# A change to a kernel

A Trainium2 kernel in Tile. Each change is traced through the code before it is run; then its result is given, and at the end why.

## The inputs

From the reference program:

~~~python
D_MODEL = 1024
BATCH = 1
SEQ = 256
DEPTH = 2
D_MIX = D_MODEL
GLA_HEADS = 4
GLA_DK = 64
GLA_DV = 128
GLA_QK = GLA_HEADS * GLA_DK
GLA_WIDTH = GLA_HEADS * GLA_DV
GLA_LOWRANK = 16
GLA_TAU = 16.0
GLA_CHUNK = 64
SSD_HEADS = 8
SSD_HEADDIM = 64
SSD_WIDTH = SSD_HEADS * SSD_HEADDIM
SSD_GROUPS = 2
SSD_STATE = 64
SSD_BC = SSD_GROUPS * SSD_STATE
SSD_CONV = 4
SSD_CONV_DIM = SSD_WIDTH + 2 * SSD_BC
SSD_CHUNK = 128
D_FF = 3584
N_EXPERTS = 8
TOP_K = 2
EPS = 1e-6
IN_SIZES = (GLA_QK, GLA_QK, GLA_WIDTH, GLA_WIDTH, GLA_LOWRANK,
            SSD_WIDTH, SSD_WIDTH, SSD_BC, SSD_BC, SSD_HEADS)
IN_SPLITS = [int(s) for s in np.cumsum(IN_SIZES)[:-1]]
D_IN_PROJ = int(sum(IN_SIZES))
kernel_name = "hybrid_gla_ssd_adaln_moe_trunk"
~~~

The reference program's inputs, by name, type and shape:

~~~text
x: float32 [1, 256, 1024]
c: float32 [1, 1024]
ada_w: float32 [2, 1024, 6144]
ada_b: float32 [2, 6144]
norm1_w: float32 [2, 1024]
w_in: float32 [2, 1024, 2840]
gla_a_w: float32 [2, 16, 256]
gla_a_b: float32 [2, 256]
gla_norm_w: float32 [2, 128]
conv_w: float32 [2, 4, 768]
conv_b: float32 [2, 768]
dt_bias: float32 [2, 8]
a_log: float32 [2, 8]
d_skip: float32 [2, 8]
ssd_norm_w: float32 [2, 512]
w_out: float32 [2, 1024, 1024]
norm2_w: float32 [2, 1024]
ffn_w_gate: float32 [1, 1024, 3584]
ffn_w_up: float32 [1, 1024, 3584]
ffn_w_down: float32 [1, 3584, 1024]
router_w: float32 [1, 1024, 8]
moe_w_gate: float32 [1, 8, 1024, 3584]
moe_w_up: float32 [1, 8, 1024, 3584]
moe_w_down: float32 [1, 8, 3584, 1024]
final_norm_w: float32 [1024]
~~~

## The kernel

This version passes the check below. Parts that the changes do not touch are left out, as marked.

~~~python
from collections import deque
from contextlib import ExitStack
import concourse.bass as bass
import concourse.tile as tile
from concourse import mybir
from concourse._compat import with_exitstack
F = mybir.dt.float32
R = mybir.dt.float32r
BF = mybir.dt.bfloat16
I32 = mybir.dt.int32
U32 = mybir.dt.uint32
AF = mybir.ActivationFunctionType
OP = mybir.AluOpType
AX = mybir.AxisListType
P = 128
D = 1024
DK = D // P
NL = 2
FF = 3584
FC = 512
NFC = FF // FC
NE = 8
EPS = 1e-6
RAW = 6
NH = 4
def dram(ap, offset, dims):
    return bass.AP(tensor=ap.tensor, offset=ap.offset + offset, ap=dims)
@with_exitstack
def trunk(ctx: ExitStack, tc: tile.TileContext, a: dict, out: bass.AP):
    nc = tc.nc
    pe, dve, act, pool, sp = nc.tensor, nc.vector, nc.scalar, nc.gpsimd, nc.sync
    const = ctx.enter_context(tc.tile_pool(name="const", bufs=1))
    wpool = ctx.enter_context(tc.tile_pool(name="wpool", bufs=NH))
    main = ctx.enter_context(tc.tile_pool(name="main", bufs=1))
    psum = ctx.enter_context(tc.tile_pool(name="psum", bufs=1, space=bass.MemoryType.PSUM))
    ctx.enter_context(tc.manual_schedule())
    uid = [0]
    def nm(s):
        uid[0] += 1
        return f"{s}_{uid[0]}"
    def ps_mm():
        return psum.tile([P, 512], F, name=nm("mm"), tag="mm", bufs=3)
    def ps_t():
        return psum.tile([P, 512], F, name=nm("pt"), tag="t", bufs=1)
    turn = [0]
    def ps_y(tag):
        return psum.tile([P, 512], F, name=nm("y"), tag=f"y{tag}", bufs=2)
    def ps_pair():
        turn[0] ^= 1
        return [ps_y(turn[0]), ps_y(turn[0])]
    def halves_of(t):
        return slice(t * P, (t + 1) * P)
    plan = []
    state = {"dma": 0, "next": 0, "part": None, "out": 0, "hold": False}
    extra, taken = [], {}
    raws, ready, later, sums = {}, deque(), deque(), deque()
    def w_item(view, shape):
        plan.append(("w", view, shape))
    def ada_item(l, j, i):
        plan.append(("ada", (l, j, i), [2, D]))
    def big(tag, shape, dt=F):
        return main.tile([P] + shape, dt, name=nm(tag), tag=tag)
    def lend(*tags):
        extra.extend(tags)
        pump()
    def pump():
        n = sum(1 for i in raws if i >= state["next"])
        while n < RAW + len(extra) and state["dma"] < len(plan):
            i = state["dma"]
            kind, what, shape = plan[i]
            state["dma"] += 1
            if kind == "bar":
                continue
            if kind == "ada":
                l, j, k = what
                view = a["ada_w"][l, k * 256:(k + 1) * 256, j * D:(j + 1) * D].rearrange("(k p) n -> p k n", p=P)
            elif kind == "adah":
                l, j, hf, k = what
                c0 = j * D + hf * 512
                view = a["ada_w"][l, k * 512:(k + 1) * 512, c0:c0 + 512].rearrange("(k p) n -> p k n", p=P)
            else:
                view = what
            if sum(1 for k in raws if taken.get(k) is None) < RAW:
                taken[i] = None
                r = wpool.tile([P] + shape, F, name=nm("raw"), tag="raw", bufs=RAW)
            else:
                taken[i] = next(g for g in extra if g not in [taken[k] for k in raws])
                r = big(taken[i], shape)
            if i == 1:
                load_x()
            if i > 8 and late:
                late.popleft()()
            sp.dma_start(r, view)
            raws[i] = r
            n += 1
    def split_half(r, shape, i):
        n = shape[0] // 2
        src = r[:, i * n:(i + 1) * n]
        h = wpool.tile([P, n] + shape[1:], R, name=nm("wh"), tag="wh", bufs=NH)
        act.activation(h, src, AF.Copy)
        lo = wpool.tile([P, n] + shape[1:], R, name=nm("wl"), tag="wl", bufs=NH)
        dve.tensor_tensor(lo, src, h.bitcast(F), op=OP.subtract)
        return i * n, n, h, lo
    def fill(limit=99):
        while limit and state["out"] < NH and state["next"] < len(plan):
            i = state["next"]
            kind, what, shape = plan[i]
            if kind == "bar":
                return
            r = raws[i]
            if kind == "w":
                if state["part"] is None:
                    ready.append(split_half(r, shape, 0))
                    state["part"] = 1
                    state["out"] += 1
                    limit -= 1
                    continue
                ready.append(split_half(r, shape, 1))
                state["part"] = None
                state["out"] += 1
                limit -= 1
            elif kind == "ada":
                ada_sum(*what, r)
            else:
                ada_half_sum(*what, r)
            state["next"] += 1
            del raws[i]
            pump()
    def pass_bar(limit=99):
        assert plan[state["next"]][0] == "bar"
        state["next"] += 1
        pump()
        fill(limit)
    def w_next():
        return ready.popleft()
    def w_done(n=1):
        state["out"] -= n
        if later:
            later.popleft()()
        if not state["hold"]:
            fill()
    first = main.tile([P, 512], F, name="first", tag="rt", bufs=2)
    prow, brow, c_rows, jp = first[:102, 0:P], first[:96, P:256], first[:DK, 256:384], first[:, 384:512].bitcast(I32)
    sp.dma_start(c_rows, a["c"].rearrange("b (k p) -> (b k) p", p=P))
    x = main.tile([P, 2, D], F, name="x")
    pool.iota(jp, pattern=[[1, P]], base=0, channel_multiplier=-1)
    ident = const.tile([P, P], F, name="ident")
    dve.tensor_scalar(ident, jp, 0.0, None, op0=OP.is_equal)
    mhalf = const.tile([P, 8], F, name="mhalf")
    pool.memset(mhalf, -0.5)
    ones = const.tile([P, 1], F, name="ones")
    pool.memset(ones, 1.0)
    dtb = const.tile([P, 3, NL, 8], F, name="dtb")
    gaw = const.tile([25, NL, 256], F, name="gaw")
    pool.memset(gaw, 0.0)
    rw = const.tile([P, DK, NE], F, name="rw")
    sw = const.tile([P, NL, DK, 24], F, name="sw")
    def load_x():
        for t in range(2):
            sp.dma_start(x[:, t, :], a["x"][0, t * P:(t + 1) * P, :])
    def small_loads():
        act.dma_start(brow, a["ada_b"].rearrange("l (s p) -> (l s) p", p=P))
        r0 = 0
        for name, n in (("norm1_w", 16), ("norm2_w", 16), ("gla_norm_w", 2), ("ssd_norm_w", 8), ("conv_b", 12)):
            act.dma_start(prow[r0:r0 + n, :], a[name].rearrange("l (k p) -> (l k) p", p=P))
            r0 += n
        act.dma_start(prow[r0:r0 + 48, :], a["conv_w"].rearrange("l w (k p) -> (l w k) p", p=P))
    small_loads()
    late = deque()
    def load_late(dst, src):
        late.append(lambda: sp.dma_start(dst, src))
    def load_sw(l):
        load_late(sw[:, l, :, 0:16], a["w_in"][l, :, 1536:1552].rearrange("(k p) n -> p k n", p=P))
        load_late(sw[:, l, :, 16:24], a["w_in"][l, :, 2832:2840].rearrange("(k p) n -> p k n", p=P))
    load_sw(0)
    for i, name in enumerate(("dt_bias", "a_log", "d_skip")):
        load_late(dtb[:, i], dram(a[name], 0, [[0, P], [8, NL], [1, 8]]))
    load_late(gaw[0:16], a["gla_a_w"].rearrange("l r d -> r l d"))
    load_late(gaw[24:25], a["gla_a_b"].rearrange("l (o d) -> o l d", o=1))
    load_sw(1)
    load_late(rw, a["router_w"][0].rearrange("(k p) e -> p k e", p=P))
    s_col = const.tile([P, DK], F, name="s_col")
    negA = const.tile([P, NL, 8], F, name="negA")
    pcol = const.tile([P, 102], F, name="pcol")
    bcol = const.tile([P, 2, 6, DK], F, name="bcol")
    mods = const.tile([P, NL, 6, DK], F, name="mods")
    msum = const.tile([P, NL, 6, DK], F, name="msum")
    pt = ps_t()
    pe.transpose(pt[:, :DK], c_rows, ident[:DK, :DK])
    act.activation(s_col, pt[:, :DK], AF.Silu)
    tri = const.tile([P, P], F, name="tri")
    dve.tensor_scalar(tri, jp, 0.0, None, op0=OP.is_ge)
    btri = const.tile([P, P], F, name="btri")
    dve.tensor_scalar(btri, jp, 0.0, 1.0 / 16.0, op0=OP.is_ge, op1=OP.mult)
    dve.memset(btri[0:64, 64:128], 0.0)
    bmask = btri.bitcast(I32)
    def pc(base, l, per, k):
        i = base + l * per + k
        return pcol[:, i:i + 1]
    def make_cols():
        p = ps_mm()
        pe.transpose(p[:, :102], prow, ident[:102, :102])
        pe.transpose(p[:, 128:224], brow, ident[:96, :96])
        act.activation(pcol, p[:, :102], AF.Copy)
        act.activation(bcol.rearrange("p l j k -> p (l j k)"), p[:, 128:224], AF.Copy)
    wide = {}
    accs = big("ada", [2, 2, 512])
    n_acc = [0]
    def ada_acc():
        n_acc[0] ^= 1
        return accs[:, n_acc[0]]
    def mult_add(acc, w, k):
        if k == 0:
            dve.tensor_scalar(acc, w, s_col[:, k:k + 1], None, op0=OP.mult)
        else:
            dve.scalar_tensor_tensor(acc, w, s_col[:, k:k + 1], acc, op0=OP.mult, op1=OP.add)
    def ada_cols(l, j, hf):
        ks = slice(4 * hf, 4 * hf + 4)
        p = ps_t()
        for k in range(4):
            pe.transpose(p[:, k * P:(k + 1) * P], wide[l, j][:, hf, k * P:(k + 1) * P], ident)
        junk = main.tile([P, 512], F, name=nm("rt"), tag="rt", bufs=2)
        for k in range(4):
            act.activation(junk[:, k * P:(k + 1) * P], p[:, k * P:(k + 1) * P], AF.Copy,
                           accum_out=msum[:, l, j, 4 * hf + k:4 * hf + k + 1])
        dve.tensor_tensor(mods[:, l, j, ks], msum[:, l, j, ks], bcol[:, l, j, ks], op=OP.add)
    def ada_half_sum(l, j, hf, i, r):
        if (l, j) not in wide:
            wide[l, j] = ada_acc()
        for kk in range(4):
            mult_add(wide[l, j][:, hf], r[:, kk], 4 * i + kk)
    def ada_half_cols(l, hf):
        ks = slice(4 * hf, 4 * hf + 4)
        p = ps_t()
        for j in (1, 0):
            for k in range(4):
                pe.matmul(p[:, 4 * j + k:4 * j + k + 1], wide[l, j][:, hf, k * P:(k + 1) * P], ones,
                          start=True, stop=True)
        dve.tensor_tensor(mods[:, l, 0:2, ks], p[:, 0:8].rearrange("p (j k) -> p j k", j=2), bcol[:, l, 0:2, ks],
                          op=OP.add)
    def ada_sum(l, j, i, r):
        if i == 0:
            ada_need(l, j - 2)
            wide[l, j] = ada_acc()
        acc = wide[l, j].rearrange("p h n -> p (h n)")
        for kk in range(2):
            mult_add(acc, r[:, kk], 2 * i + kk)
        if i == 3:
            sums.append(6 * l + j)
            later.extend([lambda: None] * 4)
            later.append(lambda: ada_cols(l, j, 0))
            later.append(lambda: (ada_cols(l, j, 1), sums.popleft()))
    def ada_need(l, j):
        while sums and sums[0] <= 6 * l + j:
            later.popleft()()
    def mm3(ps, xh, xl, wh, wl, start, stop):
        pe.matmul(ps, xh, wh, start=start, stop=False)
        pe.matmul(ps, xl, wh, start=False, stop=False)
        pe.matmul(ps, xh, wl, start=False, stop=stop)
    def row_bcast(col):
        row = main.tile([P, D], F, name=nm("row"), tag="row", bufs=1)
        for hf in range(2):
            p = ps_mm()
            for k in range(4):
                kk = hf * 4 + k
                pe.matmul(p[:, k * P:(k + 1) * P], col[:, kk:kk + 1].to_broadcast([P, P]), ident,
                          start=True, stop=True)
            act.activation(row[:, hf * 512:(hf + 1) * 512], p, AF.Copy)
        return row
    def rstd(ss, n, width):
        r = main.tile([P, n], F, name=nm("rs"), tag="rs", bufs=4)
        dve.tensor_scalar(r, ss, 1.0 / width, EPS, op0=OP.mult, op1=OP.add)
        pool.tensor_tensor(r, r, mhalf[:, 0:n], op=OP.pow)
        return r
    def row_stats(t):
        work = main.tile([P, 640], F, name=nm("xn"), tag="xn", bufs=2)
        ss = main.tile([P, 2], F, name=nm("ss"), tag="ss", bufs=2)
        def sq(hf):
            act.activation(work[:, P:], x[:, t, hf * 512:(hf + 1) * 512], AF.Square, accum_out=ss[:, hf:hf + 1])
        def finish():
            r = main.tile([P, 1], F, name=nm("rs"), tag="rs", bufs=4)
            dve.tensor_scalar(r, ss[:, 0:1], 1.0 / D, EPS, op0=OP.mult, op1=OP.add)
            dve.scalar_tensor_tensor(r, ss[:, 1:2], 1.0 / D, r, op0=OP.mult, op1=OP.add)
            pool.tensor_tensor(r, r, mhalf[:, 0:1], op=OP.pow)
            return r
        def diag(r):
            dve.tensor_scalar(work[:, :P], ident, r, None, op0=OP.mult)
            return work[:, :P]
        return sq, finish, diag
    def residual(y, row, t, hf):
        hs = slice(hf * 512, (hf + 1) * 512)
        tmp = main.tile([P, 512], F, name=nm("rt"), tag="rt", bufs=2)
        dve.tensor_tensor(tmp, y[hf], row[:, hs], op=OP.mult)
        dve.tensor_tensor(x[:, t, hs], x[:, t, hs], tmp, op=OP.add)
    def scaled(eng, tmp, src, scale, shift):
        for k in range(len(scale)):
            if eng is act and shift is None:
                act.activation(tmp[:, k], src[:, k], AF.Copy, scale=scale[k])
            elif eng is act:
                act.activation(tmp[:, k], src[:, k], AF.Identity, scale=scale[k], bias=shift[k])
            elif shift is None:
                dve.tensor_scalar(tmp[:, k], src[:, k], scale[k], None, op0=OP.mult)
            else:
                dve.tensor_scalar(tmp[:, k], src[:, k], scale[k], shift[k], op0=OP.mult, op1=OP.add)
    def split_tmp(src, scale):
        return main.tile([P, len(scale), src.shape[-1]], F, name=nm("sct"), tag="rt", bufs=2)
    def split_cols(dst_h, dst_l, src, scale, shift=None):
        tmp = split_tmp(src, scale)
        scaled(act, tmp, src, scale, shift)
        dve.tensor_copy(dst_h, tmp)
        dve.tensor_tensor(dst_l, tmp, dst_h.bitcast(F), op=OP.subtract)
    def split_pair(a0, a1, mid=None):
        tmps = [split_tmp(s_[2], s_[3]) for s_ in (a0, a1)]
        scaled(act, tmps[0], *a0[2:])
        scaled(dve, tmps[1], *a1[2:])
        if mid:
            mid()
        for i in (1, 0):
            act.activation((a0, a1)[i][0], tmps[i], AF.Copy)
        for i in (1, 0):
            dh, dl = (a0, a1)[i][:2]
            dve.tensor_tensor(dl, tmps[i], dh.bitcast(F), op=OP.subtract)
    def new_hT():
        h = main.tile([P, DK, 256], R, name=nm("hTh"), tag="hTh")
        lo = main.tile([P, DK, 256], R, name=nm("hTl"), tag="hTl")
        return h, lo
    def norm_cols(l, base, jsc, hf):
        am = main.tile([P, 4], F, name=nm("amh"), tag="amh", bufs=2)
        b0 = base + l * 8 + 4 * hf
        dve.scalar_tensor_tensor(am, mods[:, l, jsc, 4 * hf:4 * hf + 4], 1.0, pcol[:, b0:b0 + 4],
                                 op0=OP.add, op1=OP.mult)
        return am
    def transpose4(src, hf, p):
        for k in range(4):
            kk = 4 * hf + k
            pe.transpose(p[:, k * P:(k + 1) * P], src[:, kk * P:(kk + 1) * P], ident)
        return p.rearrange("p (k t) -> p k t", k=4)
    def norm_T(t, hf, dg, p):
        for k in range(4):
            kk = 4 * hf + k
            pe.matmul(p[:, k * P:(k + 1) * P], x[:, t, kk * P:(kk + 1) * P], dg, start=True, stop=True)
        return p.rearrange("p (k t) -> p k t", k=4)
    def norm_split(pvs, hT, t, ams, sh):
        ts_ = halves_of(t)
        split_pair(*[(hT[0][:, 4 * hf:4 * hf + 4, ts_], hT[1][:, 4 * hf:4 * hf + 4, ts_], pvs[hf],
                      [ams[hf][:, k:k + 1] for k in range(4)],
                      [sh[:, 4 * hf + k:4 * hf + k + 1] for k in range(4)]) for hf in range(2)])
    def down_part(ys, t, xT, part, first, last, hfs=(0, 1)):
        k, wh, wl = part
        for hf in hfs:
            hs = slice(hf * 512, (hf + 1) * 512)
            mm3(ys[t][hf], xT[0][:, k, halves_of(t)], xT[1][:, k, halves_of(t)], wh[:, 0, hs], wl[:, 0, hs],
                first, last)
    def last_parts(k0s):
        parts = []
        for k0 in k0s:
            for _ in range(2):
                k, n, wh, wl = w_next()
                parts.append((k0 + k, wh, wl))
        return parts
    def handoff(ys, row, xT, k0s, norm, t0_work):
        l, base, jsc, jsh = norm
        parts = last_parts(k0s)
        state["hold"] = True
        sq0, fin0, diag0 = row_stats(0)
        sq1, fin1, diag1 = row_stats(1)
        for hf in range(2):
# ... lines 368 to 376 left out
        for i, part in enumerate(parts):
            down_part(ys, 1, xT, part, False, i == 3, (1,))
            w_done()
            if i == 0:
                fill(1)
            if i == 1:
                pv = [norm_T(0, 0, dg0, ps_t()), norm_T(0, 1, dg0, ps_mm())]
            if i == 0:
                while later:
# ... lines 386 to 390 left out
        residual(ys[1], row, 1, 1)
        fill(1)
        sq1(1)
        r1 = fin1()
        fill(1)
        dg1 = diag1(r1)
        fill(1)
        state["hold"] = False
        pvs = []
# ... lines 400 to 402 left out
    am = const.tile([P, DK], F, name="am")
    rwa = const.tile([P, DK, NE], F, name="rwa")
    cst = const.tile([P, NE], F, name="cst")
    def router_consts():
        dve.scalar_tensor_tensor(am, mods[:, 1, 4], 1.0, pcol[:, 24:32], op0=OP.add, op1=OP.mult)
        dve.tensor_tensor(rwa, rw, am[:, :, None].to_broadcast([P, DK, NE]), op=OP.mult)
        p = ps_t()
        for k in range(DK):
            pe.matmul(p[:, :NE], mods[:, 1, 3, k:k + 1].to_broadcast([P, P]), rw[:, k], start=k == 0, stop=k == 7)
        dve.tensor_copy(cst, p[:, :NE])
    def wview(l, c0, c1, k0, k1):
        return a["w_in"][l, k0 * P:k1 * P, c0:c1].rearrange("(k p) n -> p k n", p=P)
    def tok_part(ps, hT, t, part, base=0):
        k0, n, wh, wl = part
        for k in range(n):
            kk = base + k0 + k
            mm3(ps, hT[0][:, kk, halves_of(t)], hT[1][:, kk, halves_of(t)], wh[:, k], wl[:, k], kk == 0, kk == 7)
    def quarters(pss):
        return [p[:, h * 256:(h + 1) * 256] for p in pss for h in range(2)]
    def col_part(pss, hT, part, base=0, shared=False):
        k0, n, wh, wl = part
        for ct, ps in enumerate(pss):
            cs = slice(ct * P, (ct + 1) * P)
            for k in range(n):
                kk = base + k0 + k
                mm3(ps, wh[:, k, cs], wl[:, k, cs], hT[0][:, kk], hT[1][:, kk],
                    kk == 0 and not (shared and ct % 2), kk == 7 and not (shared and ct % 2 == 0))
    def first_t0(pss, held):
        def go(hT, mid):
            pss.extend([ps_mm(), ps_mm()])
            for i in range(4):
                if i == 3:
                    mid()
                part = w_next()
                held.append(part)
                tok_part(pss[0], hT, 0, part, 4 * (i // 2))
        return go
    def first_rest(pss, held, hT):
        for i, part in enumerate(held):
            tok_part(pss[1], hT, 1, part, 4 * (i // 2))
            w_done()
    def mixer(l, mp, hT, pz, held):
        swh = mp.tile([P, DK, 24], R, name=nm("swh"), tag="swh")
        swl = mp.tile([P, DK, 24], R, name=nm("swl"), tag="swl")
        def small_split():
            act.activation(swh, sw[:, l], AF.Copy)
            dve.tensor_tensor(swl, sw[:, l], swh.bitcast(F), op=OP.subtract)
        def shared_part(pss, base):
            col_part(quarters(pss), hT, w_next(), base, shared=True)
            w_done()
        px, pq = None, []
        if l == 0:
            hT = new_hT()
            def norm_x(i, j, p):
                p = p.rearrange("p (k t) -> p k t", k=2)
                for k in range(2):
                    kk = 4 * i + 2 * j + k
                    for t in range(2):
                        pe.matmul(p[:, k, halves_of(t)], x[:, t, kk * P:(kk + 1) * P], dgs[t], start=True, stop=True)
                return p
            def norm_half(i, pv):
                am = norm_cols(0, 0, 1, i)
                args = []
                for j in range(2):
                    k0 = 4 * i + 2 * j
                    args.append((hT[0][:, k0:k0 + 2], hT[1][:, k0:k0 + 2], pv[j],
                                 [am[:, 2 * j + k:2 * j + k + 1] for k in range(2)],
                                 [mods[:, 0, 0, k0 + k:k0 + k + 1] for k in range(2)]))
                pass_bar(1)
                split_pair(*args)
                fill()
            def z_half(i):
                for _ in range(2):
                    part = w_next()
                    for t in range(2):
                        tok_part(pz[t], hT, t, part, 4 * i)
                    w_done()
            pv = [norm_x(0, j, ps_y(0)) for j in range(2)]
            ada_half_cols(0, 0)
            norm_half(0, pv)
            pz.extend([ps_mm(), ps_mm()])
            z_half(0)
            px = ps_pair()
            shared_part(px, 0)
            small_split()
            shared_part(px, 0)
            pq = ps_pair()
            shared_part(pq, 0)
            shared_part(pq, 0)
            pv = [norm_x(1, 0, ps_mm())]
            ada_half_cols(0, 1)
            pv.append(norm_x(1, 1, ps_t()))
            norm_half(1, pv)
            z_half(1)
        else:
            small_split()
            first_rest(pz, held, hT)
            px = ps_pair()
        psw = ps_t()
        for k in range(DK):
            mm3(psw[:24, :256], swh[:, k], swl[:, k], hT[0][:, k], hT[1][:, k], k == 0, k == 7)
        alrT = mp.tile([25, 256], F, name=nm("alrT"), tag="gm", bufs=1)
        pool.memset(alrT, 1.0)
        sz = mp.tile([P, 2, 512], F, name=nm("sz"), tag="sz")
        for t in range(2):
            act.activation(sz[:, t], pz[t], AF.Silu)
        dve.tensor_copy(alrT[0:24, :], psw[:24, :256])
        xin = big("xm", [2048])[:, :6 * 259].rearrange("p (c t) -> p c t", c=6)
        pool.memset(xin[:, :, 0:3], 0.0)
        kq = big("q4", [2, 4, 256])
        kep, qkT = kq[:, 0], kq[:, 1]
        pool.memset(kep, 0.0)
        qep = mp.tile([P, 2, 3, P], F, name=nm("qep"), tag="qep")
        pool.memset(qep, 0.0)
        att = []
        for t in range(2):
            z_t = mp.tile([P, 4, P], F, name=nm("attm"), tag=f"attm{t}")
            pool.memset(z_t, 0.0)
            att.append(z_t)
        ktt = mp.tile([P, 3, 256], F, name=nm("ktt"), tag="ktt")
        pool.memset(ktt, 0.0)
        s_pad = []
        for c in range(3):
            z_t = mp.tile([P, 4, P], F, name=nm("spad"), tag=f"spad{c}")
            pool.memset(z_t, 0.0)
            s_pad.append(z_t)
        s_ssd = mp.tile([P, 512], F, name=nm("sssd"), tag="sssd")
        pool.memset(s_ssd, 0.0)
        if l:
            shared_part(px, 0)
            shared_part(px, 0)
        shared_part(px, 4)
        p = ps_t()
        for t in range(2):
            pe.transpose(p[:, t * 32:t * 32 + 24], alrT[0:24, halves_of(t)], ident[:24, :24])
        dtt = mp.tile([P, 2, 8], F, name=nm("dtt"), tag="dtt")
        dve.tensor_tensor(dtt, p[:, :64].rearrange("p (t n) -> p t n", t=2)[:, :, 16:24],
                          dtb[:, 0, l][:, None, :].to_broadcast([P, 2, 8]), op=OP.add)
        shared_part(px, 4)
        for j in range(2):
            act.activation(xin[:, 2 * j:2 * j + 2, 3:259], px[j].rearrange("p (c t) -> p c t", c=2), AF.Copy)
        xce = big("xce", [8, 256])
        xc, eb = xce[:, 0:6], xce[:, 6:8]
        cb, cw = 42, 54
        def conv(ct):
            def w_(j):
                return pcol[:, cw + l * 24 + j * 6 + ct:cw + l * 24 + j * 6 + ct + 1]
            act.activation(xc[:, ct], xin[:, ct, 0:256], AF.Identity, scale=w_(0), bias=pc(cb, l, 6, ct))
            for j in range(1, 4):
                dve.scalar_tensor_tensor(xc[:, ct], xin[:, ct, j:j + 256], w_(j), xc[:, ct], op0=OP.mult, op1=OP.add)
# ... lines 553 to 568 left out
        bTp = mp.tile([P, 2, 256], F, name=nm("bTp"), tag="a2", bufs=3)
# ... lines 570 to 572 left out
        shared_part(pq, 4)
        pl = ps_t()
        for t in range(2):
            pe.matmul(pl[:, t * 256:(t + 1) * 256], alrT[:, halves_of(t)], gaw[:, l], start=True, stop=True)
        lfd = mp.tile([P, 528], F, name=nm("la"), tag="la")
        la = lfd[:, :512].rearrange("p (t d) -> p t d", t=2)
# ... lines 579 to 584 left out
        act.activation(lfd, lfd, AF.Exp, scale=-1.0)
        act.activation(lfd, lfd, AF.Ln, bias=ones[:, 0:1])
        dve.scalar_tensor_tensor(lf, pl, 0.0, lf, op0=OP.min, op1=OP.subtract)
        dve.scalar_tensor_tensor(dtt, dtt, 0.0, dta, op0=OP.max, op1=OP.add)
# ... lines 589 to 594 left out
        def x_tok(t, p):
            for ct in range(4):
                pe.transpose(p[:, ct * P:(ct + 1) * P], xc[:, ct, halves_of(t)], ident)
            act.activation(xtok[:, t], p, AF.Copy)
            dve.tensor_tensor(xdt[:, t].rearrange(h8, h=8), p.rearrange(h8, h=8),
                              dtt[:, t, :, None].to_broadcast([P, 8, 64]), op=OP.mult)
        def v_part(ps, base):
            part = w_next()
            for t in range(2):
                tok_part(ps[t], hT, t, part, base)
            w_done()
        ees = []
        def decay(t, pcb):
            pcb = [q.rearrange("p (h i) -> p h i", h=4) for q in pcb]
            for h in range(8):
                pe.matmul(pcb[h // 4][:, h % 4], dta[:, t, h:h + 1].to_broadcast([P, P]), tri, start=True, stop=True)
            if t == 0:
                both = big("q4", [2, 8, P])
# ... lines 613 to 622 left out
        def masked(t):
            gm = mp.tile([P, 2, P], F, name=nm("gm"), tag="gm", bufs=1)
            dve.tensor_tensor(gm, pGv[:, t], tri[:, None, :].to_broadcast([P, 2, P]), op=OP.mult)
            eev = ees[t].rearrange("p (g h) i -> p g h i", g=2)
            for g in range(2):
                dve.tensor_tensor(eev[:, g], eev[:, g], gm[:, g, None, :].to_broadcast([P, 4, P]), op=OP.mult)
        pv = [ps_mm(), ps_mm()]
        dec = mp.tile([P, 8], F, name=nm("dec"), tag="dec")
# ... lines 631 to 638 left out
        for dt_ in range(2):
            for t in range(2):
                pe.matmul(pbv[:, dt_, halves_of(t)], la[:, t, halves_of(dt_)], btri, start=True, stop=True)
        pcum = ps_t()
        pe.matmul(pcum[:, :16], tri, dta.rearrange("p t h -> p (t h)"), start=True, stop=True)
        x_tok(1, xp[1])
        blast = mp.tile([P, 2, 4], F, name=nm("bl"), tag="bl")
        dve.tensor_copy(blast, pbv[:, :, 63::64])
        cum = mp.tile([P, 2, 8], F, name=nm("cum"), tag="cum")
        dve.tensor_copy(cum, pcum[:, :16].rearrange("p (t h) -> p t h", t=2))
        act.activation(eb, pbv, AF.Exp)
        enb = mp.tile([P, 2, 256], F, name=nm("enb"), tag="a2", bufs=3)
        act.activation(enb, pbv, AF.Exp, scale=-1.0)
        qe = mp.tile([P, 2, 256], F, name=nm("qe"), tag="qe")
# ... lines 653 to 660 left out
        ktl = mp.tile([P, 2, 256], F, name=nm("ktl"), tag="a2", bufs=3)
# ... lines 662 to 665 left out
        ecum = mp.tile([P, 2, 8], F, name=nm("ecum"), tag="ecum")
# ... lines 667 to 669 left out
        for t in range(2):
            p = ap_[t]
            for h in range(4):
                pe.matmul(p[:, h * P:(h + 1) * P], kep[:, h, halves_of(t)], qe[:, h // 2, halves_of(t)],
                          start=True, stop=True)
            dve.copy_predicated(att[t], bmask[:, None, :].to_broadcast([P, 4, P]),
                                p.rearrange("p (h i) -> p h i", h=4))
# ... lines 677 to 679 left out
        for t in range(2):
            for g in range(2):
                pe.matmul(pGv[:, t, g], bTp[:, g, halves_of(t)], xc[:, 5, halves_of(t)], start=True, stop=True)
        v_part(pv, 4)
        v = mp.tile([P, 2, 512], F, name=nm("v"), tag="v")
# ... lines 685 to 688 left out
        def contrib(c, p):
            for dt_ in range(2):
                pe.matmul(p[:, dt_ * 256:(dt_ + 1) * 256], ktt[:, c, halves_of(dt_)],
                          v[:, c // 2, dt_ * 256:(dt_ + 1) * 256], start=True, stop=True)
            for dt_ in range(2):
                for b in range(2):
# ... lines 695 to 703 left out
        def gla_out(t, po):
            pov = po.rearrange(h8, h=4)
            inter = [c for c in (2 * t, 2 * t + 1) if c > 0]
            for h in range(4):
                pe.matmul(pov[:, h], att[t][:, h], v[:, t, h * P:(h + 1) * P], start=True, stop=False)
                for c in inter:
                    pe.matmul(pov[:, h], qep[:, h // 2, c - 1], s_pad[c - 1][:, h], start=False, stop=c == inter[-1])
            so = mp.tile([P, 4], F, name=nm("so"), tag="so", bufs=2)
            junk = main.tile([P, 4, P], F, name=nm("rt"), tag="rt", bufs=2)
# ... lines 713 to 718 left out
        def ssd_y(t, p):
            for h in range(8):
                pe.matmul(p[:, h * 64:(h + 1) * 64], ees[t][:, h], xdt[:, t, h * 64:(h + 1) * 64],
                          start=True, stop=True)
            yt = mp.tile([P, 512], F, name=nm("yt"), tag="a2", bufs=3)
            dve.tensor_tensor(yt.rearrange(h8, h=8), xtok[:, t].rearrange(h8, h=8),
                              dtb[:, 2, l, :, None].to_broadcast([P, 8, 64]), op=OP.mult)
            dve.tensor_tensor(yt, p, yt, op=OP.add)
            yts.append(yt)
        def ssd_norm(t):
            yt = yts[t]
            dve.tensor_tensor(yt, yt, sz[:, t], op=OP.mult)
            ss = mp.tile([P, 1], F, name=nm("yss"), tag="yss", bufs=2)
            act.activation(mg[:, t, 512:1024], yt, AF.Square, accum_out=ss)
            r = rstd(ss, 1, 512.0)
            dve.tensor_scalar(mg[:, t, 512:1024], yt, r, None, op0=OP.mult)
        p = ps_t()
        for t in range(2):
            n = P if t == 0 else 64
# ... lines 738 to 744 left out
        masked(0)
        p = ps_t()
        pe.transpose(p[:, :P], xc[:, 4, 0:P], ident)
        btok = mp.tile([P, P], F, name=nm("btok"), tag="gm", bufs=1)
        dve.tensor_copy(btok, p[:, :P])
        xdl = mp.tile([P, 512], F, name=nm("xdl"), tag="a2", bufs=3)
# ... lines 751 to 754 left out
        v_part(pg, 0)
        pst = ps_t()
        pe.matmul(pst, btok, xdl, start=True, stop=True)
        for g in range(2):
            ps_ = slice(g * 64, (g + 1) * 64)
# ... lines 760 to 768 left out
        pyi = ps_mm()
        pe.matmul(pyi, xc[:, 5, halves_of(1)], s_ssd, start=True, stop=True)
        yi = mp.tile([P, 512], F, name=nm("yi"), tag="a2", bufs=3)
        dve.tensor_tensor(yi.rearrange(h8, h=8), pyi.rearrange(h8, h=8),
# ... lines 773 to 780 left out
        sg = mp.tile([P, 2, 512], F, name=nm("sg"), tag="sg")
# ... lines 782 to 784 left out
        def merged_T(t, k0):
            ts_ = halves_of(t)
            cols = [pc(34, l, 4, k) if k0 else pc(32, l, 1, 0) for k in range(4)]
            split_cols(mT[0][:, k0:k0 + 4, ts_], mT[1][:, k0:k0 + 4, ts_], transpose4(mg[:, t], k0 // 4, ps_mm()), cols)
# ... lines 789 to 795 left out
        py = [ps_pair(), ps_pair()]
# ... lines 797 to 806 left out
    def down(ys, c, ths, mid=None):
        for i in range(4):
            if i == 2 and mid:
                mid()
            k, n, wh, wl = w_next()
            for t in range(len(ys)):
                down_part(ys, t, ths, (2 * (i // 2) + k, wh, wl), c == 0 and i == 0, False)
            w_done()
    def new_th(fp, width):
        th = fp.tile([P, 4, width], R, name=nm("fth"), tag="fth", bufs=2)
        tl = fp.tile([P, 4, width], R, name=nm("ftl"), tag="ftl", bufs=2)
        return th, tl
    def transp(h, ths, t, ps=ps_t):
        pv = transpose4(h, 0, ps())
        act.activation(ths[0][:, :, halves_of(t)], pv, AF.Copy)
        dve.tensor_tensor(ths[1][:, :, halves_of(t)], pv, ths[0][:, :, halves_of(t)].bitcast(F), op=OP.subtract)
    def tok_product(hT, nt):
        pss = [ps_mm() for _ in range(nt)]
        for i in range(4):
            part = w_next()
            for t in range(nt):
                tok_part(pss[t], hT, t, part, 4 * (i // 2))
            w_done()
        return pss
    def silu(fp, pss):
        s = fp.tile([P, len(pss), FC], F, name=nm("fsg"), tag="fsg", bufs=2)
        for i, p in enumerate(pss):
            act.activation(s[:, i], p, AF.Silu)
        return s
    def gated(s, pss):
        for i, p in enumerate(pss):
            dve.tensor_tensor(s[:, i], p, s[:, i], op=OP.mult)
    def dense(fp, hT, ys, first, at):
        def col_product():
            pss = [ps_mm(), ps_mm()]
            for i in range(4):
                col_part(quarters(pss), hT, w_next(), 4 * (i // 2), shared=True)
                w_done()
            return pss
# ... lines 846 to 850 left out
        for c in range(1, NFC):
            s = silu(fp, col_product())
            at(c)
            if c == 1:
                ths = new_th(fp, 256)
                for t in range(2):
                    transp(s0[:, t], ths, t, (ps_t, ps_mm)[t])
            gated(s, col_product())
            nxt = new_th(fp, 256)
# ... lines 860 to 865 left out
    def expert(fp, hT, y, at=None):
        pend = None
        at = at or (lambda c, pos: None)
        for c in range(NFC):
# ... lines 870 to 877 left out
            def mid():
                last.append(new_th(fp, P))
                transp(s[:, 0], last[0], 0)
            if pend is not None:
# ... lines 882 to 884 left out
        for hf in range(2):
# ... lines 886 to 891 left out
    def glu_items(wg, wu, wd, nt, each=None):
        def down(c):
            for i in range(2):
                f0 = c * FC + i * 256
                w_item(wd[f0:f0 + 256, :].rearrange("(k p) n -> p k n", p=P), [2, D])
                if each:
                    each()
        for c in range(NFC):
            for w in (wg, wu):
                for i in range(2):
                    w_item(w[i * 512:(i + 1) * 512, c * FC:(c + 1) * FC].rearrange("(k p) n -> p k n", p=P), [4, FC])
                    if each:
                        each()
            if c:
                down(c - 1)
        if nt == 2:
            down(NFC - 1)
        else:
            for hf in range(2):
                w_item(wd[(NFC - 1) * FC:, hf * 512:(hf + 1) * 512].rearrange("(k p) n -> p k n", p=P), [4, 512])
    def moe(mo, ys, row, mT):
        l = 1
        acc = mo.tile([P, 2, D], F, name="acc", tag="acc")
        lgT = mo.tile([NE, 256], F, name="lgT")
        lg = mo.tile([P, 2, 8], F, name="lg")
        mx = mo.tile([P, 2, 8], F, name="mx")
        ix = mo.tile([P, 2, 8], U32, name="ix")
        ixf = mo.tile([P, 2, 8], F, name="ixf")
        oh = mo.tile([P, 2, 2, 8], F, name="oh")
        pr = mo.tile([P, 2, 2], F, name="pr")
        mr = mo.tile([P, 2, 8], F, name="mr")
        mb = mo.tile([P, 2, 8], BF, name="mb")
        gates = mo.tile([P, 2, 8], F, name="gates")
        pos = mo.tile([P, 2, 8], F, name="pos")
        cnt = mo.tile([P, 8], F, name="cnt")
        cmx = mo.tile([P, 1], F, name="cmx")
        cmi = mo.tile([P, 1], I32, name="cmi")
        shc = mods[:, l, 3]
        strib = mo.tile([P, P], BF, name="strib")
        pool.tensor_tensor(strib, tri, ident, op=OP.subtract)
        onesb = mo.tile([P, P], BF, name="onesb")
        pool.memset(onesb, 1.0)
        iota_s = mo.tile([P, P], F, name="iota_s")
        pool.iota(iota_s, pattern=[[1, P]], base=0, channel_multiplier=0, allow_small_or_imprecise_dtypes=True)
        xT = big("xm", [DK, 256])
        def stat_T(t, hf, p):
            pv = transpose4(x[:, t], hf, p)
            ks = slice(4 * hf, 4 * hf + 4)
            act.activation(xT[:, ks, halves_of(t)], pv, AF.Copy)
        def logits(t, p, hf):
            for kk in range(4 * hf, 4 * hf + 4):
                pe.matmul(p[:NE, :P], rwa[:, kk], xT[:, kk, halves_of(t)], start=kk == 0, stop=kk == 7)
        def choose(t, p, r):
            dve.tensor_copy(lgT[:, halves_of(t)], p[:NE, :P])
            pe.transpose(p[:, 256:264], lgT[:, halves_of(t)], ident[:NE, :NE])
            dve.scalar_tensor_tensor(lg[:, t], p[:, 256:264], r, cst, op0=OP.mult, op1=OP.add)
            dve.max(mx[:, t], lg[:, t])
            dve.max_index(ix[:, t], mx[:, t], lg[:, t])
            dve.tensor_copy(ixf[:, t], ix[:, t])
            dve.tensor_tensor(oh[:, t], iota_s[:, None, :8].to_broadcast([P, 2, 8]),
                              ixf[:, t, 0:2, None].to_broadcast([P, 2, 8]), op=OP.is_equal)
            dve.tensor_tensor(mb[:, t], oh[:, t, 0], oh[:, t, 1], op=OP.add)
        parts = last_parts((0, 2))
        state["hold"] = True
        sq0, fin0, _ = row_stats(0)
        sq1, fin1, _ = row_stats(1)
        for hf in range(2):
# ... lines 959 to 968 left out
        for i, part in enumerate(parts):
            down_part(ys, 1, mT, part, False, i == 3, (1,))
            w_done()
            if i == 0:
                fill(1)
            if i == 1:
                stat_T(0, 0, ps_t())
                stat_T(0, 1, ps_mm())
        residual(ys[1], row, 1, 1)
# ... lines 978 to 980 left out
        for hf in range(2):
# ... lines 982 to 985 left out
        for hf in range(2):
# ... lines 987 to 989 left out
        fnw = [main.tile([P, 512], F, name=nm("fnw"), tag="xn", bufs=2) for _ in range(2)]
        for hf in range(2):
            pool.dma_start(fnw[hf], dram(a["final_norm_w"], hf * 512, [[0, P], [1, 512]]))
        pp = ps_mm()
        pe.matmul(pp[:, 0:8], strib, mb[:, 0], start=True, stop=True)
        pe.matmul(pp[:, 8:16], strib, mb[:, 1], start=True, stop=False)
        pe.matmul(pp[:, 8:16], onesb, mb[:, 0], start=False, stop=True)
        pe.matmul(pp[:, 16:24], onesb, mb[:, 0], start=True, stop=False)
        pe.matmul(pp[:, 16:24], onesb, mb[:, 1], start=False, stop=True)
        for t, r in enumerate((r0, r1)):
            dve.tensor_scalar(mr[:, t], mb[:, t], r, None, op0=OP.mult)
        dve.tensor_copy(pos, pp[:, 0:16].rearrange("p (t e) -> p t e", t=2))
        fill(1)
        def make_gates():
            dve.tensor_copy(cnt, pp[:, 16:24])
# ... lines 1005 to 1015 left out
        xgh = main.tile([P, 2, DK, P], R, name="xgh", tag="hTh")
        xgl = main.tile([P, 2, DK, P], R, name="xgl", tag="hTl")
        def slots(e, base):
            pm = mo.tile([P, 2, P], F, name=nm("pm"), tag="pm", bufs=2)
            if base:
                sl = mo.tile([P, 2], F, name=nm("sl"), tag="sl", bufs=2)
                dve.tensor_scalar(sl, pos[:, :, e], float(-base), None, op0=OP.add)
            for t in range(2):
                dve.tensor_scalar(pm[:, t], iota_s, sl[:, t:t + 1] if base else pos[:, t, e:e + 1], mr[:, t, e:e + 1],
                                  op0=OP.is_equal, op1=OP.mult)
            return pm
        def gather(pm, hf, ps, eng=act):
            p = ps()
            hs = slice(hf * 512, (hf + 1) * 512)
            for t in range(2):
                pe.matmul(p, pm[:, t], x[:, t, hs], start=t == 0, stop=t == 1)
            xs = mo.tile([P, 512], F, name=nm("xs"), tag="xs", bufs=2)
            if eng is act:
                act.activation(xs, p, AF.Copy)
            else:
                dve.tensor_copy(xs, p)
            return xs
        def gather_T(e, xs, hf, ps):
            pv = transpose4(xs, 0, ps())
            ks = slice(4 * hf, 4 * hf + 4)
            split_cols(xgh[:, e % 2, ks], xgl[:, e % 2, ks], pv, [am[:, 4 * hf + k:4 * hf + k + 1] for k in range(4)],
                       [shc[:, 4 * hf + k:4 * hf + k + 1] for k in range(4)])
        def slots_T(pm, ps=ps_t):
            pT = mo.tile([P, 2, P], R, name=nm("pT"), tag="pT", bufs=2)
            p = ps()
            for t in range(2):
                pe.transpose(p[:, t * P:(t + 1) * P], pm[:, t], ident)
            dve.tensor_scalar(pT, p[:, :256].rearrange("p (t s) -> p t s", t=2), 0.0, None, op0=OP.is_gt)
            return pT
        def y_split(y, hf, row=None):
            yh = mo.tile([P, 512], R, name=nm("yh"), tag="yh", bufs=2)
            yl = mo.tile([P, 512], R, name=nm("yl"), tag="yl", bufs=2)
            src = y[hf]
            if row is not None:
                src = main.tile([P, 512], F, name=nm("rt"), tag="rt", bufs=2)
                dve.tensor_tensor(src, y[hf], row[:, hf * 512:(hf + 1) * 512], op=OP.mult)
            act.activation(yh, src, AF.Copy)
            dve.tensor_tensor(yl, src, yh.bitcast(F), op=OP.subtract)
            return yh, yl
        def combine(e, pT, yhl, hf, first, dst, ps=ps_mm):
            hs = slice(hf * 512, (hf + 1) * 512)
            for t in range(2):
                p = ps()
                pe.matmul(p, pT[:, t], yhl[0], start=True, stop=False)
                pe.matmul(p, pT[:, t], yhl[1], start=False, stop=True)
                g = gates[:, t, e:e + 1]
                if first:
                    dve.tensor_scalar(dst[:, t, hs], p, g, None, op0=OP.mult)
                else:
                    dve.scalar_tensor_tensor(dst[:, t, hs], p, g, dst[:, t, hs], op0=OP.mult, op1=OP.add)
        def finisher():
            ss = mo.tile([P, 2, 2], F, name=nm("fss"), tag="fss")
            xf = mo.tile([P, 2, D], F, name=nm("xf"), tag="acc")
            def sq(hf):
                for t in range(2):
                    junk = main.tile([P, 512], F, name=nm("rt"), tag="rt", bufs=2)
                    act.activation(junk, xo[:, t, hf * 512:(hf + 1) * 512], AF.Square, accum_out=ss[:, t, hf:hf + 1])
            def weigh(hf):
                hs = slice(hf * 512, (hf + 1) * 512)
                for t in range(2):
                    dve.tensor_tensor(xf[:, t, hs], xo[:, t, hs], fnw[hf], op=OP.mult)
            def write():
                rs = []
                for t in range(2):
                    r = mo.tile([P, 1], F, name=nm("fr"), tag="fr", bufs=2)
                    dve.tensor_scalar(r, ss[:, t, 0:1], 1.0 / D, EPS, op0=OP.mult, op1=OP.add)
                    dve.scalar_tensor_tensor(r, ss[:, t, 1:2], 1.0 / D, r, op0=OP.mult, op1=OP.add)
                    pool.tensor_tensor(r, r, mhalf[:, 0:1], op=OP.pow)
                    rs.append(r)
                weigh(1)
                for t in range(2):
# ... lines 1092 to 1098 left out
        xs = [gather(pm, 0, ps_mm), gather(pm, 1, ps_mm, dve)]
        gather_T(0, xs[0], 0, ps_t)
        fill(1)
        gather_T(0, xs[1], 1, ps_mm)
        pT = slots_T(pm)
        state["hold"] = False
        fill()
        g2 = None
        prev = None
        for e in range(NE):
# ... lines 1109 to 1112 left out
            def free():
                return ps_y(other)
            def at(c, where):
                nonlocal g2
                if e == 0 and (c, where) == (0, "u"):
                    make_gates()
                if e == 0 and (c, where) == (1, "g"):
                    g2 = row_bcast(mods[:, l, 5])
                if prev is not None:
# ... lines 1122 to 1142 left out
                    t = c - 2
                    for hf in range(2):
                        hs = slice(hf * 512, (hf + 1) * 512)
                        dve.tensor_tensor(acc[:, t, hs], acc[:, t, hs], g2[:, hs], op=OP.mult)
                        dve.tensor_tensor(xo[:, t, hs], x[:, t, hs], acc[:, t, hs], op=OP.add)
            if e == NE - 2:
                extra.remove("xm")
            if final:
                xo = big("xm", [2, D])
            expert(mo, (xgh[:, e % 2], xgl[:, e % 2]), y, at=at)
            prev = (e, pT, y, nxt["y0"])
            pT = nxt.get("pT")
        sq, weigh, write = finisher()
        y1 = y_split(y, 1, g2)
        combine(NE - 1, prev[1], prev[3], 0, False, xo)
        sq(0)
        combine(NE - 1, prev[1], y1, 1, False, xo)
        sq(1)
        weigh(0)
        write()
        wg, wu, wd = a["moe_w_gate"][0], a["moe_w_up"][0], a["moe_w_down"][0]
        over = nc.values_load(cmi[0:1, 0:1], min_val=0, max_val=P)
        with tc.If(over > 0):
            for e in range(NE):
                pm = slots(e, P)
                for hf in range(2):
                    gather_T(e, gather(pm, hf, ps_mm), hf, ps_mm)
                pT = slots_T(pm)
                y = ps_pair()
                first_item = len(plan)
                glu_items(wg[e], wu[e], wd[e], 1)
                assert state["next"] == first_item
                pump()
                fill()
                expert(mo, (xgh[:, e % 2], xgl[:, e % 2]), y)
                for hf in range(2):
                    combine(e, pT, y_split(y, hf, g2), hf, False, xo)
            sq, weigh, write = finisher()
            for hf in range(2):
                sq(hf)
            weigh(0)
            write()
    ada_rest = deque((l, j, i) for l in range(NL) for j in range(6) for i in range(4) if l or j > 1)
    def ada_next():
        if ada_rest:
            ada_item(*ada_rest.popleft())
    def mixer_items(l):
        def w(c0, c1, i):
            w_item(wview(l, c0, c1, 4 * i, 4 * i + 4), [4, 512])
        def more(n=1):
            for _ in range(n if l == 0 else 0):
                ada_next()
        z, xs_, q, v, g = (1552, 2064), (2064, 2576), (0, 512), (512, 1024), (1024, 1536)
        if l == 0:
            for j in (1, 0):
                for i in range(2):
                    plan.append(("adah", (0, j, 0, i), [4, 512]))
            plan.append(("bar", None, None))
            w(*z, 0)
            w(*xs_, 0)
            for i in range(2):
                plan.append(("adah", (0, 1, 1, i), [4, 512]))
            w(*q, 0)
            for i in range(2):
                plan.append(("adah", (0, 0, 1, i), [4, 512]))
            plan.append(("bar", None, None))
            w(*z, 1)
            w(*xs_, 1)
        else:
            for c in (z, xs_):
                for i in range(2):
                    w(*c, i)
        more()
        w_item(wview(l, 2576, 2832, 0, 8), [8, 256])
        for c, ns in ((q, (0, 0)), (v, (1, 1)), (g, (2, 2))):
            for i in range(2):
                if l or c is not q or i:
                    w(*c, i)
                more(ns[i])
        for k0, n in ((4, 3), (6, 2), (0, 0), (2, 0)):
            w_item(a["w_out"][l, k0 * P:(k0 + 2) * P, :].rearrange("(k p) n -> p k n", p=P), [2, D])
            more(n)
        if l == 0:
            assert ada_rest[0] == (0, 5, 0), ada_rest[0]
    mixer_items(0)
    cnt_ = [0]
    def each():
        if cnt_[0] % 6 < 4:
            ada_next()
        cnt_[0] += 1
    glu_items(a["ffn_w_gate"][0], a["ffn_w_up"][0], a["ffn_w_down"][0], 2, each)
    assert not ada_rest, len(ada_rest)
    mixer_items(1)
    for e in range(NE):
        glu_items(a["moe_w_gate"][0, e], a["moe_w_up"][0, e], a["moe_w_down"][0, e], 1)
    pump()
    dgs = []
    for t in range(2):
        sq, fin, diag = row_stats(t)
        sq(0)
        sq(1)
        dgs.append(diag(fin()))
    fill()
    make_cols()
    with tc.tile_pool(name="mix0", bufs=1) as mp:
        py, g1, mT = mixer(0, mp, None, [], [])
    with tc.tile_pool(name="ffn", bufs=1) as fp:
        pss, held = [], []
        hT = handoff(py, g1, mT, (0, 2), (0, 16, 4, 3), first_t0(pss, held))
        ys = [ps_pair(), ps_pair()]
        g2 = [None]
        def at(c):
            if c == NFC - 1:
                g2[0] = row_bcast(mods[:, 0, 5])
        ths = dense(fp, hT, ys, (pss, held), at)
        while later:
            later.popleft()()
        lend("ada")
        pz, held = [], []
        hT = handoff(ys, g2[0], ths, (0, 2), (1, 0, 1, 0), first_t0(pz, held))
    with tc.tile_pool(name="mix1", bufs=1) as mp:
        py, g1, mT = mixer(1, mp, hT, pz, held)
    with tc.tile_pool(name="moe", bufs=1) as mo:
        moe(mo, py, g1, mT)
_INS = ["x", "c", "ada_w", "ada_b", "norm1_w", "w_in", "gla_a_w", "gla_a_b", "gla_norm_w", "conv_w", "conv_b",
        "dt_bias", "a_log", "d_skip", "ssd_norm_w", "w_out", "norm2_w", "ffn_w_gate", "ffn_w_up", "ffn_w_down",
        "router_w", "moe_w_gate", "moe_w_up", "moe_w_down", "final_norm_w"]
def kernel(**inputs):
    import numpy as np
    import concourse.bacc as bacc
    from concourse.bass_utils import run_bass_kernel_spmd
    nc = bacc.Bacc("TRN2", target_bir_lowering=False, num_devices=1)
    arrays, aps = {}, {}
    for name in _INS:
        v = np.ascontiguousarray(inputs[name])
        arrays["in_" + name] = v
        aps[name] = nc.dram_tensor("in_" + name, v.shape, mybir.dt.from_np(v.dtype), kind="ExternalInput").ap()
    o = nc.dram_tensor("out_0", (1, 256, D), F, kind="ExternalOutput").ap()
    with tile.TileContext(nc) as tc:
        trunk(tc, aps, o)
    r = run_bass_kernel_spmd(nc, [arrays], core_ids=[0])
    return r.results[0]["out_0"]
~~~

## The check

Each version is built for the chip and then run in the instruction-level simulator with its race detector on. The run must end, and the outputs must be finite and agree with the reference within bounds. A version can fail by a data race, a semaphore race, a deadlock, NaN or inf, wrong values, a read of memory that it has not written, or a refusal by the build. The simulator fills memory that was never written with NaN and refuses most reads of bytes that still belong to an earlier tile. Tile gives a tile its slot at its first write; tiles of one tag take their slots in the order in which the code first writes them, while other ready work may be reordered; a deadlock over slots is found when the kernel is built. The race detector takes semaphore waits and drains, with what follows from them, as order. Queue order serves between TensorE's matmuls and transposes, except in the row-tile case below; on another engine it does not order a compute instruction's write after an earlier compute instruction's read, whatever the distance. It also counts as data races, when nothing orders them, two engines on one PSUM bank and 32-partition quadrant, reads included; two matmuls from different row tiles of one tiling mode into one bank and quadrant; and two Pool instructions in which different Q7 cores both read or both write the same 16 partitions, the cores being counted from each operand's start partition. A wait on an engine's compute instruction covers its earlier compute instructions. Most reads of SBUF or PSUM bytes last written under another tensor's name are refused, padding included.

## Change 1, to the kernel above

~~~diff
--- before.py
+++ after.py
@@ -229,13 +229,12 @@
             wide[l, j] = ada_acc()
         for kk in range(4):
             mult_add(wide[l, j][:, hf], r[:, kk], 4 * i + kk)
-    def ada_half_cols(l, hf):
+    def ada_half_colsum(l, j, hf, p):
+        for k in range(4):
+            pe.matmul(p[:, 4 * j + k:4 * j + k + 1], wide[l, j][:, hf, k * P:(k + 1) * P], ones, start=True, stop=True)
+    def ada_half_cols(l, hf, p):
         ks = slice(4 * hf, 4 * hf + 4)
-        p = ps_t()
-        for j in (1, 0):
-            for k in range(4):
-                pe.matmul(p[:, 4 * j + k:4 * j + k + 1], wide[l, j][:, hf, k * P:(k + 1) * P], ones,
-                          start=True, stop=True)
+        ada_half_colsum(l, 0, hf, p)
         dve.tensor_tensor(mods[:, l, 0:2, ks], p[:, 0:8].rearrange("p (j k) -> p j k", j=2), bcol[:, l, 0:2, ks],
                           op=OP.add)
     def ada_sum(l, j, i, r):
@@ -478,7 +477,9 @@
                         tok_part(pz[t], hT, t, part, 4 * i)
                     w_done()
             pv = [norm_x(0, j, ps_y(0)) for j in range(2)]
-            ada_half_cols(0, 0)
+            pc_ = ps_t()
+            ada_half_colsum(0, 1, 0, pc_)
+            ada_half_cols(0, 0, pc_)
             norm_half(0, pv)
             pz.extend([ps_mm(), ps_mm()])
             z_half(0)
@@ -488,9 +489,11 @@
             shared_part(px, 0)
             pq = ps_pair()
             shared_part(pq, 0)
+            pc_ = ps_t()
+            ada_half_colsum(0, 1, 1, pc_)
             shared_part(pq, 0)
             pv = [norm_x(1, 0, ps_mm())]
-            ada_half_cols(0, 1)
+            ada_half_cols(0, 1, pc_)
             pv.append(norm_x(1, 1, ps_t()))
             norm_half(1, pv)
             z_half(1)
@@ -1197,7 +1200,8 @@
             for j in (1, 0):
                 for i in range(2):
                     plan.append(("adah", (0, j, 0, i), [4, 512]))
-            plan.append(("bar", None, None))
+                    if (j, i) in ((1, 0), (0, 1)):
+                        plan.append(("bar", None, None))
             w(*z, 0)
             w(*xs_, 0)
             for i in range(2):
@@ -1236,13 +1240,14 @@
     for e in range(NE):
         glu_items(a["moe_w_gate"][0, e], a["moe_w_up"][0, e], a["moe_w_down"][0, e], 1)
     pump()
+    fill()
     dgs = []
     for t in range(2):
         sq, fin, diag = row_stats(t)
         sq(0)
         sq(1)
         dgs.append(diag(fin()))
-    fill()
+    pass_bar()
     make_cols()
     with tc.tile_pool(name="mix0", bufs=1) as mp:
         py, g1, mT = mixer(0, mp, None, [], [])
~~~

### Trace

1. The diff, hunk by hunk.
   - `ada_half_colsum(l, j, hf, p)` is split out. It runs four fp32 matmuls of `wide[l, j]` against `ones` into PSUM columns 4j..4j+3. `ada_half_cols` now takes `p`, sums only j=0, and keeps the DVE add into `mods`.
   - In `mixer`, `pc_ = ps_t()` (tag `t`, bufs=1) is filled by j=1 and then j=0 before `norm_half(0, pv)`.
   - In the second half, `pc_` is taken and filled for j=1 between the two `shared_part(pq, 0)` calls, and j=0 follows after `norm_x(1, 0, ps_mm())`.
   - In `mixer_items`, one bar after the four first-half `adah` items becomes two bars, at (1,0) and (0,1).
   - In the main body, `fill()` moves ahead of the `row_stats` loop and `pass_bar()` follows the loop.

2. Column sums, first half. Do both halves of `p[:, 0:8]` get written before the DVE add? j=1 writes columns 4..7 and j=0 writes 0..3, each with `start=True, stop=True`. A `first_mm` clears has_written bits and leaves data, as the Trainium skill's PSUM page states, and nothing accumulates afterwards. Eight columns are written and eight are read. This closes on `ada_half_colsum(l, 0, hf, p)`.

3. Column sums, second half, with the single `t` slot. Does anything take tag `t` between `pc_ = ps_t()` and the add? The code between is `shared_part(pq, 0)`, `norm_x(1, 0, ps_mm())` and `w_done()`. The calls to `norm_x` and `shared_part` touch tags `mm` and `y`. `w_done` could pop `later`, whose entries call `ada_cols` and hence `ps_t()`. `later` is filled only by `ada_sum` at i == 3, from `ada` items, and `more()` adds those after the third bar, so `later` is empty. The next `ps_t()` is `norm_x(1, 1, ps_t())`, after the add. No slot cycle arises.

4. Is `wide[0, 1][:, 1]` complete when the early j=1 sum is coded? The items `("adah", (0, 1, 1, i))` stand before `w(*q, 0)`. `fill` takes items in order, and the first `shared_part(pq, 0)` has popped a q part, so both `ada_half_sum` calls have been traced. The matmul reads finished sums, and Tile's dependence tracking orders DVE before TensorE. `wide[0, 0][:, 1]` comes from items after q and before the last bar. They are filled while `state["out"] < NH`, and the later `pass_bar` asserts that `next` stands at the bar, so their place in the queue is unchanged from before.

5. Bars against passes. The plan now begins:
   - 0: adah j=1 i=0
   - 1: bar
   - 2: adah j=1 i=1
   - 3, 4: adah j=0
   - 5: bar
   - 6: z
   - 7: xs
   - 8, 9: adah
   - 10: q
   - 11, 12: adah
   - 13: bar

   That is three bars. The passes are the main-body `pass_bar()` and two `pass_bar(1)` in `norm_half`, also three. The early `fill()` consumes item 0 and returns at index 1. `pass_bar()` asserts index 1, sets `next` to 2, consumes 2, 3, 4 and returns at 5. `norm_half(0, ...)` then asserts index 5. The counts agree.

6. `pump`, since its body has tests on plan indices. The lines in order are `i = state["dma"]`, `state["dma"] += 1`, `if kind == "bar": continue`, and further down `if i == 1: load_x()` and `if i > 8 and late: late.popleft()()`. First trip: i=0, kind adah, DMA issued, `i == 1` false. Second trip: i=1, and kind is now `"bar"`, so `continue` leaves the iteration before the `load_x` test. Third trip: i=2, test false. Middle trip: i=5 is a bar and is skipped. With RAW = 6 the first pump stops after six loads (0, 2, 3, 4, 6, 7). `state["dma"]` only grows, so index 1 never comes again.

7. Before the change, index 1 was the second adah item, so `load_x()` ran there. Is there another writer of `x`? `load_x` is called nowhere else in the printed code. `x = main.tile([P, 2, D], F, name="x")` only declares the tile. The other printed write is `dve.tensor_tensor(x[:, t, hs], x[:, t, hs], tmp, op=OP.add)` in `residual`, far later and itself a read. Left-out lines lie inside functions that run after the `row_stats` loop, so they cannot come first.

8. First reader of `x`. The loop in the main body calls `sq(0)`, which is `act.activation(work[:, P:], x[:, t, hf * 512:(hf + 1) * 512], AF.Square, accum_out=...)`. ScalarE reads 512 columns of a tile that no instruction has written, for t=0 and hf=0. The next readers are the `norm_x` matmuls on `x[:, t, kk * P:(kk + 1) * P]`. Those bytes hold the simulator's NaN fill, and no tile named `x` has written them. This fault holds on every schedule.

9. The remaining index test, `i > 8`. Its first pop now falls at index 9, an adah item, where it used to fall at q. The ten entries of `late` therefore go out one non-bar item sooner relative to the work, which only brings `sw` earlier. No fault is found there.

10. The early `fill()` ahead of `row_stats`. It needs `s_col`, written by the `Silu` activation earlier, and `raws[0]`, loaded in `pump()`. The sums go to `accs` through `tensor_scalar` for k == 0 first, so nothing is read before its first write.

11. Weighing. The PSUM tag, the bar count and the column sums all hold. The new bar lands on index 1, which is the trigger for `load_x()`, so the input `x` is never brought in and the first `Square` reads an unwritten tile. The NaN it would carry onward comes after that read. The forecast is a failure by a read of never-written memory.

Verdict before the run: it reads memory that it has not written, or goes out of bounds (chance of passing: 2 in 100).

### Result

The version read memory that it had not written, or went out of bounds.

~~~text
RuntimeError: Attempt to read data for sbuf tensor x_71 (id: 7) accessed memory that's uninitialized
~~~

## Trying a fix

Steps 6 to 8 found this: the refused tensor `x_71` is the tile `x`, read by the first `Square`. A repair must fire `load_x()` once inside the first `pump()`; index 2, now the second adah item, keeps its old place. The `i > 8` test needs no shift.

~~~diff
--- before.py
+++ after.py
@@ -87,5 +87,5 @@
                 taken[i] = next(g for g in extra if g not in [taken[k] for k in raws])
                 r = big(taken[i], shape)
-            if i == 1:
+            if i == 2:
                 load_x()
             if i > 8 and late:
~~~

Index 2 is an adah item reached once by the first `pump()`, so both loads of `x` are issued before `row_stats`, directly before the second weight load as in the passing version. Three bars meet three passes, and tag `t` is free again before `norm_x(1, 1, ps_t())`. The remaining risk is a later fault hidden by the early stop, such as slot order around the held `pc_`; none was found in the printed lines. Chance of passing: 93 in 100.

The patched version passed the check.

The run confirms that `load_x()` at index 2 suffices for the check; the patched version was not run on a chip. The patch cures the fault and gives up no part of the change. "A repair must fire `load_x()` once inside the first `pump()`" is too strict: a direct call before the `row_stats` loop would also write `x`. The message names the tensor; that the first `Square` is the reader comes from the code. The early stop could not have hidden a deadlock over the held `pc_`: such a deadlock is found when the kernel is built, and the first version had already been built when the simulator refused the read.

## Why change 1 failed

The rule that decides the case comes from the code of `pump`: an index that `continue` skips never reaches the tests below it, and `state["dma"]` never returns to it. Before the change, index 1 was the second `adah` item and the nearest bar stood at index 4, so the test was reached.

A chip would be harmed too, though not run: the input never reaches SBUF, so the kernel would compute from leftover bytes.

The trace in hindsight. The decisive step is step 6, which runs `pump` by hand; steps 7 and 8 complete it. Two side remarks are inexact, without effect on the forecast: step 8 calls the `norm_x` matmuls the next readers, but `sq(1)` and both squares for t=1 read `x` before them; and step 9 says that only `sw` comes earlier, but all ten `late` loads do. Recounted: bars at 1, 5 and 13 against three passes; six first loads at 0, 2, 3, 4, 6, 7; ten entries in `late`, with the first pop at index 9 where q held that place before. The first result confirms the unwritten `x` and, since the build came first, that there is no deadlock over tag `t`; the run stopped short of the column sums. The patched version keeps the column sums and the held `pc_`, and the earlier start of the `late` loads, and passed the check.

To carry over. When a change inserts an entry into a list whose positions trigger side effects, such as `if i == 1: load_x()`, recount which entry now sits at each tested position, and check whether an earlier `continue` skips it.
